# A change to a kernel

A Trainium2 kernel in raw Bass. Each change is traced through the code before it is run; then its result is given, and at the end why.

## The inputs

From the reference program:

~~~python
D_MODEL = 1024
BATCH = 1
SEQ = 128
DEPTH = 2
DEC_BATCH = 1
DEC_SEQ = 128
PAST_LEN = 128
GRID_W = 64
D_CONV = 512
N_HEADS = 8
HEAD_DIM = 64
V_DIM = 2 * HEAD_DIM
ATTN_W = N_HEADS * V_DIM
AXIS_DIM = HEAD_DIM // 2
ROPE_BASE = 10000.0
Q_BLOCK = 128
D_FF = 2816
N_EXPERTS = 8
TOP_K = 2
D_FF_EXPERT = 1408
N_DENSE = (DEPTH + 1) // 2
N_MOE = DEPTH // 2
ALPHA = (2 * DEPTH) ** 0.25
BETA = (8 * DEPTH) ** -0.25
LN_EPS = 1e-5
D_IN = 3 * D_CONV + 3 * ATTN_W + 2 * D_MODEL
IN_SPLITS = [D_CONV, 2 * D_CONV, 3 * D_CONV, 3 * D_CONV + ATTN_W, 3 * D_CONV + 2 * ATTN_W,
             3 * D_CONV + 3 * ATTN_W, 3 * D_CONV + 3 * ATTN_W + D_MODEL]
kernel_name = 'hybrid_diffusion_conv_diffattn_step'
_drawn_inputs = setup_inputs
def setup_inputs(seed: int = 0) -> dict:
    key = jax.random.key(seed)
    ks = iter(jax.random.split(key, 40))
    def nrm(shape, scale):
        return jax.random.normal(next(ks), shape, jnp.float32) * scale
    d = D_MODEL
    return {
        'x_prompt': nrm((BATCH, SEQ, d), 1.0),
        'x_sample': nrm((DEC_BATCH, DEC_SEQ, d), 1.0),
        'cache_k': nrm((DEC_BATCH, DEPTH, N_HEADS, PAST_LEN, V_DIM), 1.0),
        'cache_v': nrm((DEC_BATCH, DEPTH, N_HEADS, PAST_LEN, V_DIM), 1.0),
        'c': nrm((DEC_BATCH, d), 1.0),
        'c_ctx': nrm((d,), 1.0),
        'ln_in_g': 1.0 + nrm((d,), 0.02),
        'ln_in_b': nrm((d,), 0.02),
        'ada_w': nrm((DEPTH, d, 6 * d), 0.5 * d ** -0.5),
        'ada_b': nrm((DEPTH, 6 * d), 0.02),
        'w_in': nrm((DEPTH, d, D_IN), d ** -0.5),
        'conv_w': nrm((DEPTH, 3, D_CONV), 0.5),
        'conv_b': nrm((DEPTH, D_CONV), 0.02),
        'w_conv_out': nrm((DEPTH, D_CONV, d), D_CONV ** -0.5),
        'lam_q1': nrm((DEPTH, HEAD_DIM), 0.1),
        'lam_k1': nrm((DEPTH, HEAD_DIM), 0.1),
        'lam_q2': nrm((DEPTH, HEAD_DIM), 0.1),
        'lam_k2': nrm((DEPTH, HEAD_DIM), 0.1),
        'subln_g': 1.0 + nrm((DEPTH, V_DIM), 0.02),
        'w_attn_out': nrm((DEPTH, ATTN_W, d), ATTN_W ** -0.5),
        'w_out': nrm((DEPTH, d, d), BETA * d ** -0.5),
        'ln1_g': 1.0 + nrm((DEPTH, d), 0.02),
        'ln1_b': nrm((DEPTH, d), 0.02),
        'ln2_g': 1.0 + nrm((DEPTH, d), 0.02),
        'ln2_b': nrm((DEPTH, d), 0.02),
        'ffn_w_gate': nrm((N_DENSE, d, D_FF), d ** -0.5),
        'ffn_w_up': nrm((N_DENSE, d, D_FF), d ** -0.5),
        'ffn_w_down': nrm((N_DENSE, D_FF, d), BETA * D_FF ** -0.5),
        'moe_router': nrm((N_MOE, d, N_EXPERTS), d ** -0.5),
        'moe_w_gate': nrm((N_MOE, N_EXPERTS, d, D_FF_EXPERT), d ** -0.5),
        'moe_w_up': nrm((N_MOE, N_EXPERTS, d, D_FF_EXPERT), d ** -0.5),
        'moe_w_down': nrm((N_MOE, N_EXPERTS, D_FF_EXPERT, d), BETA * D_FF_EXPERT ** -0.5),
    }
def setup_inputs(seed=0):
    import zlib
    import numpy as np
    out = dict(_drawn_inputs(seed))
    spreads = {}
    factors = {'ln_in_b': 2.677,
     'conv_b': 31.312,
     'lam_q1': 7.013,
     'lam_k1': 8.0,
     'lam_q2': 6.765,
     'lam_k2': 8.0,
     'subln_g': 39.687,
     'ln_in_g': 2.774}
    for name, (base, spread) in spreads.items():
        noise = np.random.default_rng([zlib.crc32(name.encode()), seed]).standard_normal(out[name].shape)
        drawn = base * np.exp(spread * noise) if base else spread * noise
        out[name] = __import__('jax').numpy.asarray(drawn.astype(out[name].dtype))
    for name, factor in factors.items():
        out[name] = (out[name] * factor).astype(out[name].dtype)
    return out
~~~

## The kernel

This version passes the check below. Parts that the changes do not touch are left out, as marked.

~~~python
import math
from contextlib import ExitStack
import concourse.bass as bass
from concourse import mybir
F32 = mybir.dt.float32
F32R = mybir.dt.float32r
ALU = mybir.AluOpType
ACT = mybir.ActivationFunctionType
AX_X = mybir.AxisListType.X
P = 128
D = 1024
KD = D // P
T = 128
G = 2
DEPTH = 2
# ... lines 16 to 22 left out
NE = 8
DENSE_PARTS = 2816 // FF
COL = 512
D_IN = 6656
IN_BLOCKS = D_IN // COL
ADA_BLOCKS = 6 * D // COL
QUAD = 4
# ... lines 30 to 33 left out
ALPHA = (2 * DEPTH) ** 0.25
EPS = 1e-5
SCALE = HD ** -0.5
SLOTS = 3
PARTS = 4
UNIT = 1024
DOWN = [(0, 4), (4, 8), (8, 11)]
CHUNKS = len(DOWN)
PER_EXPERT = 2 * CHUNKS + len(DOWN)
JOBS = HEADS * G
IDLE = 8
PASSES = NE + 3
B_GB, B_GC, B_U, B_Q, B_K, B_V, B_GCONV, B_GATTN = 0, 1, 2, 3, 5, 7, 9, 11
# ... lines 47 to 49 left out
def program(nc, a, out):
    with ExitStack() as ctx:
        def sb(name, shape, dt=F32):
            return ctx.enter_context(nc.sbuf_tensor(name, shape, dt))
        def sem(name):
            return ctx.enter_context(nc.semaphore(name))
# ... lines 56 to 67 left out
        ident = sb("ident", [P, P])
# ... lines 69 to 78 left out
        st = sb("st", [P, G, 2, 6])
        mv = sb("mv", [P, G, 2])
        sd = sb("sd", [P, G + 1])
        rstd = sb("rstd", [P, G])
# ... lines 83 to 96 left out
        rs = sb("rs", [P, 8, G])
        one_hot = sb("one_hot", [P, G, NE])
        before = sb("before", [P, P])
# ... lines 100 to 110 left out
        bank = [ctx.enter_context(nc.psum_tensor(f"bank{i}", [P, COL], F32)) for i in range(8)]
        x_rows = nc.dram_tensor("x_rows", [(PASSES + 1) * P, D], F32, kind="Internal").ap()
        gate_rows = nc.dram_tensor("gate_rows", [2 * DEPTH, G, D], F32, kind="Internal").ap()
# ... lines 114 to 117 left out
        gate_bc = [[flat[:, b * 1024:(b + 1) * 1024] for b in bs] for bs in ((B_K, B_K + 1), (B_U, B_GATTN + 1))]
        h = flat[:, B_GCONV * 1024:B_GCONV * 1024 + G * FF].rearrange("p (g f) -> p g f", g=G)
        tokens = flat[:, B_K * 1024:(B_K + 2) * 1024].rearrange("p (g d) -> p g d", g=G)
        slot_no = cache[:, 0, 0, :]
        last_terms = cache[:, 0, 3:3 + 2 * G, :].rearrange("p (i g) t -> p i g t", i=2)
# ... lines 123 to 128 stand in the diff
        p_buf = att[:, 1024:1536].rearrange("p (b k) -> p b k", b=2)
        pT_buf = att[:, 1536:2048].rearrange("p (b k) -> p b k", b=2)
        vec_rows, bias_rows, c_rows = (flat[:, 12288 + i * P:12288 + (i + 1) * P] for i in range(3))
        ln_gb = [flat[:, b * 1024:(b + 2) * 1024].rearrange("p (w d) -> p w d", w=2) for b in (B_GCONV, 0, 0, 0, 0)]
# ... lines 133 to 154 left out
        raw_in = [[sem(f"raw_in{i}_{u}") for u in range(2)] for i in range(SLOTS)]
        hi_done = sem("hi_done")
        lo_done = sem("lo_done")
        parts_free = sem("parts_free")
        in_out0 = sem("in_out0")
        in_out1 = sem("in_out1")
        ld_vec, ld_x, ld_small, ld_lam = sem("ld_vec"), sem("ld_x"), sem("ld_small"), sem("ld_lam")
        ld_c, ld_cache, ld_ln = sem("ld_c"), sem("ld_cache"), sem("ld_ln")
        stored, kv_kept = sem("stored"), sem("kv_kept")
        ident_ok, const_ok = sem("ident_ok"), sem("const_ok")
        pool_s, dve_s, act_s = sem("pool_s"), sem("dve_s"), sem("act_s")
        c_zero, c_t, silu_ok, cond_zero, ada_sum, ada_out = (
            sem(n) for n in ("c_zero", "c_t", "silu_ok", "cond_zero", "ada_sum", "ada_out"))
        vec_t, vec_ok = sem("vec_t"), sem("vec_ok")
        stats_ok, std_ok, nmr_ok, xhat_ok, x_ok = (sem(n) for n in ("stats_ok", "std_ok", "nmr_ok", "xhat_ok", "x_ok"))
        group_out = sem("group_out")
        ada_cols, ada_kept, coef_ok = sem("ada_cols"), sem("ada_kept"), sem("coef_ok")
        xhat_t, mod_act, mod_dve, mod_hi, mod_ok = (sem(n) for n in ("xhat_t", "mod_act", "mod_dve", "mod_hi", "mod_ok"))
        gcu_ok, conv_t, conv_f, conv_hi, conv_ok = (
            sem(n) for n in ("gcu_ok", "conv_t", "conv_f", "conv_hi", "conv_ok"))
        conv_out = sem("conv_out")
        lam_dot, lam_exp, roped = sem("lam_dot"), sem("lam_exp"), sem("roped")
        j_qk, j_qkT, j_s, j_max, j_exp, j_p, j_pT, j_pTc, j_o, j_oc, j_sq = (
            sem(n) for n in ("j_qk", "j_qkT", "j_s", "j_max", "j_exp", "j_p", "j_pT", "j_pTc", "j_o", "j_oc", "j_sq"))
        j_s0 = sem("j_s0")
        osd_ok, on_ok, oT_t, oT_hi, oT_ok = (sem(n) for n in ("osd_ok", "on_ok", "oT_t", "oT_hi", "oT_ok"))
        merged, m_t, m_hi, m_ok = (sem(n) for n in ("merged", "m_t", "m_hi", "m_ok"))
        gate_t, gate_row, gate_kept = sem("gate_t"), sem("gate_row"), sem("gate_kept")
        gate_in = [sem("gate_in0"), sem("gate_in1")]
        g_silu, h_ok, hT_t, hT_hi_ok, hT_ok = (sem(n) for n in ("g_silu", "h_ok", "hT_t", "hT_hi_ok", "hT_ok"))
# ... lines 185 to 190 stand in the diff
        xt_t, xt_ok, mask_ok, pos_mm, plan_ok, rows_ok = (sem(n) for n in ("xt_t", "xt_ok", "mask_ok", "pos_mm", "plan_ok", "rows_ok"))
        rows_zero, x_sent, x_in, gx_t, gx_hi, gx_ok = (sem(n) for n in ("rows_zero", "x_sent", "x_in", "gx_t", "gx_hi", "gx_ok"))
        y_ok, y_sent, y_kept, y_gated = (sem(n) for n in ("y_ok", "y_sent", "y_kept", "y_gated"))
        y_in = [[sem(f"y_in{i}_{g}") for g in range(G)] for i in range(2)]
        idle_zero, r_col, r_max, r_exp = (sem(n) for n in ("idle_zero", "r_col", "r_max", "r_exp"))
# ... lines 196 to 256 left out
        def multiplied(eng, q, s, unit=PARTS - 1):
            eng.wait_ge(parts_free, q * (PARTS * SLOTS) + (PARTS * s + unit + 1 + PARTS))
        block = ctx.enter_context(nc.Block())
        @block.sync
        def _(sp):
# ... lines 262 to 302 left out
            def y_store(p, done):
                sp.wait_ge(y_ok, p * 2 + 2)
                sp.dma_start(y_rows[bass.ds(p * P, P), :], y_slot).then_inc(done, 16)
# ... lines 306 to 325 left out
            last_pass = sp.value_load(plan[0:1, 0:1], min_val=NE - 1, max_val=PASSES - 1)
# ... lines 327 to 330 left out
            for half in range(2):
                for g, done in enumerate((fin_ok, x_ok)):
                    sp.wait_ge(done, 2 * DEPTH * g + half + 1)
                    sp.dma_start(out[g][0][:, half * COL:(half + 1) * COL], x[:, g, half * COL:(half + 1) * COL]).then_inc(stored, 16)
            sp.wait_ge(kv_kept, 64 * DEPTH)
            sp.wait_ge(stored, 16 * 2 * G)
        @block.gpsimd
        def _(pool):
            n_self = [0]
            def then(ins):
                n_self[0] += 1
                ins.then_inc(pool_s, 1)
                pool.wait_ge(pool_s, n_self[0])
# ... lines 344 to 348 left out
            pool.sem_inc(ident_ok, 1)
# ... lines 350 to 354 left out
            pool.sem_inc(const_ok, 1)
# ... lines 356 to 359 left out
            pool.dma_start(bias_rows[0:DEPTH * 6 * KD, :], a["ada_b"].rearrange("l (n p) -> (l n) p", p=P)).then_inc(ld_vec, 16)
# ... lines 361 to 378 left out
            pool.sem_inc(const_ok, 1)
# ... lines 380 to 382 left out
            def load_ln(n):
                g, b = [(a["ln_in_g"], a["ln_in_b"]), (a["ln1_g"][0], a["ln1_b"][0]), (a["ln2_g"][0], a["ln2_b"][0]),
                        (a["ln1_g"][1], a["ln1_b"][1]), (a["ln2_g"][1], a["ln2_b"][1])][n]
                pool.dma_start(ln_gb[n][:, 0, :], g.unsqueeze(0).to_broadcast([P, D])).then_inc(ld_ln, 16)
                pool.dma_start(ln_gb[n][:, 1, :], b.unsqueeze(0).to_broadcast([P, D])).then_inc(ld_ln, 16)
            def make_x(n):
# ... lines 389 to 393 left out
                pool.sem_inc(x_ok, 1)
            for l in range(DEPTH):
# ... lines 396 to 417 left out
                for n in (2 * l, 2 * l + 1):
                    if n % 2:
                        pool.wait_ge(merged, 2 * l + 2)
                    for g in range(G):
                        pool.dma_start(gate_bc[n % 2][g], gate_rows[n, g:g + 1, :].to_broadcast([P, D])).then_inc(gate_in[n % 2], 16)
# ... lines 423 to 438 left out
            pool.wait_ge(ld_ln, 32 * 2 * DEPTH)
            for i in range(2 * G):
                pool.wait_ge(gx_t, i + 2)
                g = i // 2
                then(pool.tensor_tensor(x[:, g, :], x[:, g, :] if i % 2 else xhat[:, g, :], ln_gb[3][:, i % 2, :],
                                        ALU.add if i % 2 else ALU.mult))
            pool.sem_inc(x_ok, 1)
            load_ln(4)
            pool.wait_ge(y_kept, 16)
            pool.wait_ge(rows_go, 1)
            for g in range(G):
# ... lines 450 to 455 stand in the diff
            def then(ins):
                act_n[0] += 1
                ins.then_inc(act_s, 1)
                act.wait_ge(act_s, act_n[0])
            def hi(q, s, units=range(PARTS), kind=FULL):
                for unit in units:
                    at, n = cut(kind, unit)
# ... lines 463 to 466 left out
                    at += half * 2 * UNIT
                    nc.scalar.activation(w_hi[:, unit, 0:n], raw[:, r, at:at + n], ACT.Copy).then_inc(hi_done, 1)
            def ln_std(n, g):
                act.wait_ge(stats_ok, G * n + g + 1)
                nc.scalar.activation(sd[:, g:g + 1], mv[:, g, 1:2], ACT.Sqrt, bias=eps_c[:, 0:1]).then_inc(std_ok, 1)
            def ln_scale(n, g):
# ... lines 473 to 475 left out
                for half in range(2):
                    at = slice(half * COL, (half + 1) * COL)
                    nc.scalar.activation(xhat[:, g, at], x[:, g, at], ACT.Identity, bias=nmr[:, g:g + 1], scale=rstd[:, g:g + 1])\
                        .then_inc(xhat_ok, 1)
            def modulate(n, g):
                act.wait_ge(xhat_t, 2 * (G * n + g) + 1)
                for k in range(4):
                    ins = nc.scalar.activation(modulated[:, g, k, :], bank[4 * g][:, k * T:(k + 1) * T], ACT.Identity,
                                               bias=modB[:, n, k, g:g + 1], scale=modA[:, n, k, g:g + 1])
                ins.then_inc(mod_act, 1)
            def modulated_hi(n, g, half):
# ... lines 487 to 489 left out
                at = slice(4 * half, 4 * half + 4)
                nc.scalar.activation(xT_hi[:, at, g, :], modulated[:, g, at, :], ACT.Copy).then_inc(mod_hi, 1)
# ... lines 492 to 513 left out
            def ada_copy(i):
# ... lines 515 to 517 left out
                nc.scalar.activation(ada_rows[:, ROWS_AT[i], :], bank[ADA][:, :], ACT.Copy).then_inc(ada_out, 1)
            def gates_in_rows(l):
                act.wait_ge(gate_t, l + 1)
                nc.scalar.activation(ada_rows[0:KD, 0, :], bank[0][0:KD, :], ACT.Copy).then_inc(gate_row, 1)
            def expert(q, ec, last):
                for j in range(PER_EXPERT):
# ... lines 524 to 527 left out
                    if j in (2, 4, 6):
                        c = j // 2 - 1
                        k0, k1 = DOWN[c]
                        act.wait_ge(hT_t, ec * CHUNKS + (c + 1))
                        for g in range(G):
                            ins = nc.scalar.activation(hT_hi[:, k0:k1, g, :],
                                                       bank[2 + g][:, 0:(k1 - k0) * T].rearrange("p (k t) -> p k t", t=T),
                                                       ACT.Copy)
# ... lines 536 to 538 left out
                    if j in (0, 2, 4):
                        n = WIDE[j // 2]
                        multiplied(act, q + j // SLOTS, j % SLOTS)
# ... lines 542 to 544 left out
            def gathered(p):
                for i in range(2):
                    act.wait_ge(gx_t, p + 1)
                    nc.scalar.activation(xT_hi[:, 4 * i:4 * i + 4, 0, :], four(bank[i]), ACT.Copy).then_inc(gx_hi, 1)
            def one_pass(q, p, last):
                for j in range(PER_EXPERT):
                    nq, ns, n = q + (j + 1) // SLOTS, (j + 1) % SLOTS, (KINDS + [FULL])[j + 1]
                    ahead = j < PER_EXPERT - 1 or not last
                    if j in (3, 5, 7):
                        c = (j - 3) // 2
                        k0, k1 = DOWN[c]
                        act.wait_ge(hT_t, (p + DENSE_PARTS) * CHUNKS + (c + 1))
                        nc.scalar.activation(hT_hi[:, k0:k1, 0, :], bank[4 + c % 2][:, 0:(k1 - k0) * T].rearrange("p (k t) -> p k t", t=T),
                                             ACT.Copy).then_inc(hT_hi_ok, 1)
                    if ahead:
                        hi(nq, ns, (0, 1), n)
                    if j == 2 and last:
                        act.wait_ge(back_t, 1)
                        nc.scalar.activation(last_selT, bank[5][:, 0:G * P].rearrange("p (g t) -> p g t", g=G), ACT.Copy)\
# ... lines 564 to 588 stand in the diff
                        nc.scalar.activation(h[:, 0, c * COL:c * COL + n], bank[c % 2][:, 0:n], ACT.Silu).then_inc(g_silu, 1)
            act.wait_ge(c_zero, 1)
            act.dma_start(c_rows[0:KD, :], a["c_ctx"].rearrange("(n p) -> n p", p=P)).then_inc(ld_c, 16)
            act.dma_start(c_rows[KD:2 * KD, :], a["c"][0].rearrange("(n p) -> n p", p=P)).then_inc(ld_c, 16)
# ... lines 593 to 596 left out
            at = G * (QUAD - 1)
            nc.scalar.activation(cond_st[:, :, at:at + G], cond[:, :, :].rearrange("p g k -> p k g"), ACT.Copy).then_inc(silu_ok, 1)
# ... lines 599 to 604 left out
            for l in range(DEPTH):
# ... lines 606 to 617 left out
                def evacuated(pos):
                    b, banks = ORDER_IN[pos], in_banks(pos)
                    multiplied(act, *slot(l, pos))
                    if b < B_GCONV:
                        if b == B_V:
                            act.wait_ge(x_ok, 2 * l + 1)
                        nc.scalar.activation(blk(b, 0), banks[0][:, :], ACT.Copy).then_inc(in_out0, 1)
# ... lines 625 to 627 left out
                def conv_part(c):
                    act.wait_ge(conv_f, KC * l + c + 1)
                    nc.scalar.activation(hT_hi[:, c, :, :], conv_res(c), ACT.Copy).then_inc(conv_hi, 1)
                def qk_kept(j):
# ... lines 632 to 635 left out
                    nc.scalar.activation(qkT[:, j % 2, 0:n], bank[QK][:, 0:n], ACT.Copy).then_inc(j_qkT, 1)
# ... lines 637 to 651 left out
                def heads_std(half):
                    act.wait_ge(j_sq, JOBS * l + JOBS // 2 * (half + 1))
                    at = slice(JOBS // 2 * half, JOBS // 2 * (half + 1))
                    nc.scalar.activation(osd[:, at], osq[:, at], ACT.Sqrt, bias=eps_c[:, 0:1], scale=1.0 / VD).then_inc(osd_ok, 1)
                def heads_turned(some):
                    for i in some:
                        act.wait_ge(oT_t, 4 * l + i + 1)
                        k0 = 4 - 4 * (i // 2)
                        nc.scalar.activation(hT_hi[:, k0:k0 + 4, i % 2, :], four(bank[i]), ACT.Copy,
                                             scale=sublng[:, l:l + 1]).then_inc(oT_hi, 1)
# ... lines 662 to 709 left out
                else:
                    act.wait_ge(slot_mm, 1)
                    nc.scalar.activation(slot_no, bank[3][:, P:2 * P], ACT.Copy).then_inc(slot_ok, 1)
# ... lines 713 to 718 left out
                    nc.scalar.activation(rs[:, 2, :], rs[:, 2, :], ACT.Exp).then_inc(r_exp, 1)
                    act.sem_inc(y_sent, 16)
                    for i, picked in enumerate((sel_half, gx_t)):
                        act.wait_ge(picked, 1)
                        nc.scalar.activation(xT_hi[:, 4 * i:4 * i + 4, 0, :], four(bank[i]), ACT.Copy).then_inc(gx_hi, 1)
                    one_pass(q0, 0, False)
                    act.wait_ge(plan_ok, 1)
                    last_pass = act.value_load(plan[0:1, 0:1], min_val=NE - 1, max_val=PASSES - 1)
# ... lines 727 to 732 left out
                    act.wait_ge(rstd_ok, 1)
                    nc.scalar.activation(before[:, :], ident[:, :], ACT.Copy, scale=rstd[:, 0:1]).then_inc(diag_ok, 1)
# ... lines 735 to 738 left out
        def _(dve):
            dve_n = [0]
            V = nc.vector
            def then(ins):
                dve_n[0] += 1
                ins.then_inc(dve_s, 1)
                dve.wait_ge(dve_s, dve_n[0])
            def lo(q, s, units=range(PARTS), kind=FULL):
                for unit in units:
                    at, n = cut(kind, unit)
# ... lines 749 to 753 left out
            def statistics(g):
                for half in range(2):
                    ins = V.bn_stats(st[:, g, half, :], x[:, g, half * COL:(half + 1) * COL])
                then(ins)
                V.bn_aggr(mv[:, g, :], st[:, g, :, :].rearrange("p a b -> p (a b)")).then_inc(stats_ok, 1)
# ... lines 759 to 774 left out
            def modulated_rests(n, g, half):
                dve.wait_ge(mod_hi, 2 * (G * n + g) + half + 1)
                at = slice(4 * half, 4 * half + 4)
                V.tensor_tensor(xT_lo[:, at, g, :], modulated[:, g, at, :], xT_hi[:, at, g, :].bitcast(F32), ALU.subtract)\
                    .then_inc(mod_ok, 1)
            def residual_norm(n, q):
# ... lines 781 to 785 left out
                def added(g, half):
                    at = slice(half * COL, (half + 1) * COL)
# ... lines 788 to 831 left out
            def expert(q, ec, last):
                for j in range(PER_EXPERT):
# ... lines 834 to 837 left out
                    if j in (2, 4, 6):
                        c = j // 2 - 1
                        k0, k1 = DOWN[c]
                        dve.wait_ge(hT_hi_ok, ec * CHUNKS + (c + 1))
# ... lines 842 to 848 left out
                    if j in (1, 3, 5):
                        c, n = j // 2, WIDE[j // 2]
                        multiplied(dve, q + j // SLOTS, j % SLOTS)
                        dve.wait_ge(g_silu, ec * CHUNKS + (c + 1))
# ... lines 853 to 856 left out
            def route():
# ... lines 858 to 873 left out
                dve.sem_inc(mask_ok, 1)
                then(V.tensor_tensor(rs[:, 2, :], rs[:, 1, :], rs[:, 0, :], ALU.subtract))
                dve.sem_inc(r_max, 1)
# ... lines 877 to 889 left out
            def places():
# ... lines 891 to 911 left out
                V.tensor_scalar(row_no[:, :, :], row_f[:, :, :], float(NE * P), None, ALU.add).then_inc(rows_ok, 1)
            def passes():
# ... lines 914 to 916 left out
                for i in range(PASSES - NE):
                    then(V.scalar_tensor_tensor(out=chosen, in0=rank, scalar=float(i), in1=wide[:, 0, NE:2 * NE], op0=ALU.is_equal, op1=ALU.mult))
                    then(V.tensor_tensor_reduce(out=junk, in0=chosen, in1=iota[:, :], scale=1.0, scalar=float(NE), op0=ALU.mult,
                                                op1=ALU.add, accum_out=plan_f[:, NE + i:NE + i + 1]))
                then(V.tensor_copy(plan[:, :], plan_f[:, :]))
                dve.sem_inc(plan_ok, 1)
                then(V.tensor_scalar(off[:, 0:1], plan_f[:, 0:1], -float(P), float(NE * P + 1), ALU.mult, ALU.add))
                then(V.tensor_scalar(last_rel[:, :, :], row_f[:, :, :], off[:, 0:1], None, ALU.add))
            def gathered(p, halves=range(2)):
                for i in halves:
                    dve.wait_ge(gx_hi, p * 2 + (i + 1))
                    V.tensor_tensor(xT_lo[:, 4 * i:4 * i + 4, 0, :], four(bank[i]),
                                    xT_hi[:, 4 * i:4 * i + 4, 0, :].bitcast(F32), ALU.subtract).then_inc(gx_ok, 1)
            def back_selected():
                dve.wait_ge(slot_ok, 1)
                for i in range(2):
                    for g in range(G):
                        ins = V.tensor_scalar(last_terms[:, i, g, :], slot_no, last_rel[:, i, g:g + 1], rs[:, 3 + i, g:g + 1],
                                              ALU.is_equal, ALU.mult)
                then(ins)
                V.tensor_tensor(last_sel, last_terms[:, 0], last_terms[:, 1], ALU.add).then_inc(back_sel, 1)
            def one_pass(q, p, last, between={}):
                for j in range(PER_EXPERT):
                    nq, ns, n = q + (j + 1) // SLOTS, (j + 1) % SLOTS, (KINDS + [FULL])[j + 1]
                    ahead = j < PER_EXPERT - 1 or not last
                    if j in (3, 5, 7):
                        c = (j - 3) // 2
                        k0, k1 = DOWN[c]
                        dve.wait_ge(hT_hi_ok, (p + DENSE_PARTS) * CHUNKS + (c + 1))
                        V.tensor_tensor(hT_lo[:, k0:k1, 0, :], bank[4 + c % 2][:, 0:(k1 - k0) * T].rearrange("p (k t) -> p k t", t=T),
                                        hT_hi[:, k0:k1, 0, :].bitcast(F32), ALU.subtract).then_inc(hT_ok, 1)
                    if ahead:
                        lo(nq, ns, (0, 1), n)
                    if j == 7 and not last:
                        gathered(p + 1)
                    if ahead:
# ... lines 953 to 958 stand in the diff
                        c, n = j // 2, WIDE[j // 2]
                        multiplied(dve, q + j // SLOTS, j % SLOTS)
# ... lines 961 to 998 stand in the diff
                t4 = [rope_t[:, i * 256:(i + 1) * 256].rearrange("p (m c i) -> p m c i", c=2, i=16) for i in range(4)]
                cos = rope[:, 0, :].rearrange("p (c i) -> p c i", c=2).unsqueeze(1).to_broadcast([P, 8, 2, 16])
                sin = rope[:, 1, :].rearrange("p (c i) -> p c i", c=2).unsqueeze(1).to_broadcast([P, 8, 2, 16])
# ... lines 1002 to 1008 left out
            def rotate_sums(b):
                x1, x2, t4, _, _ = rotated(b)
                V.tensor_tensor(x1, t4[0], t4[1], ALU.subtract)
                then(V.tensor_tensor(x2, t4[2], t4[3], ALU.add))
# ... lines 1013 to 1017 left out
            def ada_keep(i, cols):
                b0, b1 = GROUPS[i]
                l, v, at = b0 // ADA_BLOCKS, b0 % ADA_BLOCKS // 2, b0 % QUAD
                bias = biasT[:, 4 * b0:4 * b1].rearrange("p (b c) -> p b c", c=4).unsqueeze(3).to_broadcast([P, b1 - b0, 4, G])
                then(V.tensor_tensor(adaT[:, l, v:v + (b1 - b0) // 2, :, :].rearrange("p v (h c) g -> p (v h) c g", h=2),
                                     cols.rearrange("p (c b g) -> p b c g", b=QUAD, g=G)[:, at:at + b1 - b0], bias, ALU.add))
                dve.sem_inc(ada_kept, 1)
# ... lines 1025 to 1031 left out
            def coefficients(n):
# ... lines 1033 to 1039 left out
                dve.sem_inc(coef_ok, 1)
            coefficients(0)
            for l in range(DEPTH):
# ... lines 1043 to 1056 left out
                def evacuated(pos):
                    b = ORDER_IN[pos]
                    multiplied(dve, *slot(l, pos))
                    if b == B_V:
                        dve.wait_ge(x_ok, 2 * l + 1)
# ... lines 1062 to 1083 left out
                def heads_scaled(half):
                    at = slice(JOBS // 2 * half, JOBS // 2 * (half + 1))
# ... lines 1086 to 1088 left out
                    V.tensor_tensor(o, o, ors[:, at].unsqueeze(2).to_broadcast([P, 8, VD]), ALU.mult).then_inc(on_ok, 1)
                def heads_rests(some):
                    for i in some:
                        dve.wait_ge(oT_hi, 4 * l + i + 1)
                        k0 = 4 - 4 * (i // 2)
                        at = (slice(None), slice(k0, k0 + 4), i % 2, slice(None))
                        V.scalar_tensor_tensor(out=hT_lo[at], in0=four(bank[i]), scalar=sublng[:, l:l + 1],
                                               in1=hT_hi[at].bitcast(F32), op0=ALU.mult, op1=ALU.subtract).then_inc(oT_ok, 1)
# ... lines 1097 to 1103 left out
                def difference(j):
# ... lines 1105 to 1109 left out
                    V.scalar_tensor_tensor(out=p_buf[:, y, 0:n], in0=e_buf[:, y, 1, 0:n], scalar=rsum[:, r, 1:2],
                                           in1=e_buf[:, y, 0, 0:n], op0=ALU.mult, op1=ALU.add).then_inc(j_p, 1)
# ... lines 1112 to 1117 left out
                for tick in range(1, TICKS + 1):
                    pos, unit = divmod(tick - 1, PARTS)
                    if tick == 3:
# ... lines 1121 to 1123 left out
                        for i in range(2):
                            ins = V.tensor_tensor_reduce(out=lamv[:, 2 * i, :], in0=lamv[:, 2 * i, :], in1=lamv[:, 2 * i + 1, :],
                                                         scale=1.0, scalar=0.0, op0=ALU.mult, op1=ALU.add,
# ... lines 1127 to 1150 left out
                    if unit == 3 and pos - 1 in ROTATED:
                        rotate_sums(ORDER_IN[pos - 1])
                        dve.sem_inc(roped, 1)
                    if tick == GCU_AT:
# ... lines 1155 to 1157 left out
                        dve.sem_inc(gcu_ok, 1)
# ... lines 1159 to 1177 left out
                def merge(half):
# ... lines 1179 to 1182 left out
                    V.tensor_tensor(work[:, B_GCONV + half, :], work[:, B_GCONV + half, :], work[:, B_GATTN + half, :], ALU.add)\
                        .then_inc(merged, 1)
                def merged_rests(some):
                    for i in some:
                        dve.wait_ge(m_hi, 4 * l + i + 1)
                        at = (slice(None), slice(4 * (i // 2), 4 * (i // 2) + 4), i % 2, slice(None))
                        V.tensor_tensor(xT_lo[at], four(bank[i]), xT_hi[at].bitcast(F32), ALU.subtract).then_inc(m_ok, 1)
# ... lines 1190 to 1205 left out
                else:
# ... lines 1207 to 1211 left out
                    gathered(0, (1,))
                    lo(q0, 0, (3,))
                    one_pass(q0, 0, False, {2: passes, 4: gates})
                    last_pass = dve.value_load(plan[0:1, 0:1], min_val=NE - 1, max_val=PASSES - 1)
# ... lines 1216 to 1222 stand in the diff
                pe.matmul(o, hi, wh, start=start, stop=False)
                pe.matmul(o, lo, wh, start=False, stop=False)
                return pe.matmul(o, hi, wl, start=False, stop=stop)
            def unit_ready(q, s, unit):
# ... lines 1227 to 1229 left out
            def idle_products(n, b=2):
                for i in range(n):
                    ins = pe.matmul(bank[b][:, :], idle[:, 0:P], idle[:, :], start=i == 0, stop=i == n - 1)
                return ins
# ... lines 1234 to 1307 left out
            def expert(q, ec, start, last, norm):
                def transpose_h(c):
                    k0, k1 = DOWN[c]
                    pe.wait_ge(h_ok, ec * CHUNKS + (c + 1))
# ... lines 1312 to 1316 left out
                for j in range(2 * CHUNKS):
                    jq, js, c = q + j // SLOTS, j % SLOTS, j // 2
                    n = WIDE[c]
                    if j % 2 == 0:
                        if c:
                            pe.wait_ge(g_silu, ec * CHUNKS + c)
# ... lines 1323 to 1330 left out
                    else:
                        if c:
                            pe.wait_ge(hT_ok, ec * CHUNKS + c)
# ... lines 1334 to 1337 left out
                for d, (k0, k1) in enumerate(DOWN):
                    if d == 2:
                        pe.wait_ge(hT_ok, ec * CHUNKS + CHUNKS)
# ... lines 1341 to 1347 left out
            def gather(p):
                pe.wait_ge(x_in, p * 16)
                for k in range(KD):
                    ins = pe.transpose(bank[k // 4][:, (k % 4) * T:(k % 4 + 1) * T], x_slot[:, k * P:(k + 1) * P], ident[:, :])
                ins.then_inc(gx_t, 1)
            def one_pass(q, p, first, last):
                hc = (p + DENSE_PARTS) * CHUNKS
                def transpose_h(c):
                    k0, k1 = DOWN[c]
                    pe.wait_ge(h_ok, hc + (c + 1))
                    for k in range(k0, k1):
                        ins = pe.transpose(bank[4 + c % 2][:, (k - k0) * T:(k - k0 + 1) * T], h[:, 0, k * P:(k + 1) * P], ident[:, :])
                    ins.then_inc(hT_t, 1)
                for j in range(2 * CHUNKS):
# ... lines 1362 to 1374 left out
                    if j == 1 and last:
                        pe.wait_ge(back_sel, 1)
                        pe.wait_ge(hT_ok, hc)
                        for g in range(G):
                            ins = pe.transpose(bank[5][:, g * P:(g + 1) * P], last_sel[:, g, :], ident[:, :])
                        ins.then_inc(back_t, 1)
                    if j == 4 and last:
                        pe.wait_ge(back_ok, 1)
                    if j in (2, 4):
# ... lines 1384 to 1389 stand in the diff
                    for unit in rows(q + j // SLOTS, j % SLOTS, [bank[6:8]], hT_hi, hT_lo, k0, k1, d == 0, d == CHUNKS - 1):
                        pass
                    if d == 0:
                        transpose_h(CHUNKS - 1)
                        if not last:
                            pe.wait_ge(g_silu, hc + CHUNKS)
                            gather(p + 1)
            ACC = [bank[4:6], bank[6:8]]
            pe.sem_inc(parts_free, PARTS)
            pe.wait_ge(ident_ok, 1)
            pe.wait_ge(ld_c, 32)
            pe.transpose(bank[7][:, 0:P], c_rows, ident[:, :]).then_inc(c_t, 1)
            pe.wait_ge(silu_ok, 2)
            def ada_half(h):
# ... lines 1404 to 1409 left out
                at = G * (QUAD - 1 - v)
                for j in range(4):
                    c0 = 2 * seat_half * UNIT + j * COL
                    ins = pe.matmul(bank[ADA][32 * j:32 * j + 32, :], cond_st[:, 4 * half + j, at:at + 32], raw[:, r, c0:c0 + COL],
# ... lines 1414 to 1425 left out
            pe.transpose(bank[6][:, P:2 * P], bias_rows, ident[:, :]).then_inc(vec_t, 1)
# ... lines 1427 to 1434 left out
            for l in range(DEPTH):
# ... lines 1436 to 1564 left out
                if l:
                    pe.matmul(bank[3][:, P:2 * P], all_ones[:, :], before[:, :], start=True, stop=False)
                    pe.matmul(bank[3][:, P:2 * P], all_ones[:, :], ident[:, :], start=False, stop=True).then_inc(slot_mm, 1)
# ... lines 1568 to 1572 left out
                else:
# ... lines 1574 to 1593 left out
                    idle_products(IDLE, 0)
# ... lines 1595 to 1604 left out
                    idle_products(3, 0)
# ... lines 1606 to 1614 left out
                    one_pass(q0, 0, True, False)
                    pe.wait_ge(plan_ok, 1)
                    last_pass = pe.value_load(plan[0:1, 0:1], min_val=NE - 1, max_val=PASSES - 1)
                    with pe.Fori(1, last_pass) as p:
# ... lines 1619 to 1640 stand in the diff
        "conv_w", "conv_b", "w_conv_out", "lam_q1", "lam_k1", "lam_q2", "lam_k2", "subln_g", "w_attn_out", "w_out",
        "ln1_g", "ln1_b", "ln2_g", "ln2_b", "ffn_w_gate", "ffn_w_up", "ffn_w_down", "moe_router", "moe_w_gate",
        "moe_w_up", "moe_w_down"]
_OUTS = [(1, T, D), (1, T, D), (1, DEPTH, HEADS, T, VD), (1, DEPTH, HEADS, T, VD)]
# ... lines 1645 to 1666 left out
~~~

## The check

Each version is built for the chip and then run in the instruction-level simulator with its race detector on. The run must end, and the outputs must be finite and agree with the reference within bounds. A version can fail by a data race, a semaphore race, a deadlock, NaN or inf, wrong values, a read of memory that it has not written, or a refusal by the build. The simulator fills memory that was never written with NaN and refuses most reads of bytes that still belong to an earlier tile.

## Change 1, to the kernel above

~~~diff
--- before.py
+++ after.py
@@ -123,6 +123,7 @@
         last_sel, last_selT = cache[:, 1, 0:G, :], cache[:, 1, G:2 * G, :]
         first_sel = cache[:, 0, 1:1 + G, :]
         x_slot, y_slot = tokens[:, 0, :], tokens[:, 1, :]
+        last_y = [y_slot, h[:, 1, 0:2 * COL]]
         best_y = [flat[:, b * 1024:(b + 2) * 1024].rearrange("p (g d) -> p g d", g=G) for b in (B_Q, B_V)]
         att = flat[:, B_GATTN * 1024:(B_GATTN + 2) * 1024]
         e_buf = att[:, 0:1024].rearrange("p (b s k) -> p b s k", b=2, s=2)
@@ -185,6 +186,7 @@
         sel_ok, sel_half = sem("sel_ok"), sem("sel_half")
         back_sel, back_t, back_ok, rows_summed, back_mm = (
             sem(n) for n in ("back_sel", "back_t", "back_ok", "rows_summed", "back_mm"))
+        x_scaled, rows_added, last_gated = sem("x_scaled"), sem("rows_added"), sem("last_gated")
         slot_mm, slot_ok = sem("slot_mm"), sem("slot_ok")
         scaled_ok, rstd_ok, diag_ok, fin_mm, fin_ok = (sem(n) for n in ("scaled_ok", "rstd_ok", "diag_ok", "fin_mm", "fin_ok"))
         rows_go = sem("rows_go")
@@ -450,6 +452,12 @@
                 for i in range(2):
                     pool.indirect_dma_start(best_y[i][:, g, :], None, y_rows,
                                             bass.IndirectOffsetOnAxis(ap=row_no[:, i, g:g + 1], axis=0)).then_inc(y_in[i][g], 16)
+            pool.wait_ge(gate_in[1], 16 * G * 2)
+            for g in range(G):
+                pool.wait_ge(rows_summed, g + 1)
+                then(pool.tensor_tensor(best_y[0][:, g, :], best_y[0][:, g, :], gate_bc[1][g], ALU.mult))
+                pool.wait_ge(x_scaled, g + 1)
+                pool.tensor_tensor(x[:, g, :], x[:, g, :], best_y[0][:, g, :], ALU.add).then_inc(rows_added, 1)
         @block.scalar
         def _(act):
             act_n = [0]
@@ -564,25 +572,26 @@
                             .then_inc(back_ok, 1)
                     if j == 7 and not last:
                         gathered(p + 1)
-                    if j == 8:
-                        if last:
-                            act.wait_ge(y_kept, 16)
-                        else:
-                            act.wait_ge(y_sent, p * 16 + 16)
+                    if j == 8 and not last:
+                        act.wait_ge(y_sent, p * 16 + 16)
                         multiplied(act, q + j // SLOTS, j % SLOTS, 1)
                         nc.scalar.activation(y_slot[:, 0:COL], bank[6][:, :], ACT.Copy).then_inc(y_ok, 1)
                     if ahead:
                         hi(nq, ns, (2, 3), n)
-                    if j == 7 and last:
-                        for g in range(G):
-                            act.wait_ge(y_in[0][g], 16)
-                            nc.scalar.activation(best_y[0][:, g, :], best_y[0][:, g, :], ACT.Copy, scale=rs[:, 3, g:g + 1])\
-                                .then_inc(y_gated, 1)
-                    if j == 8:
+                    if j in (5, 6) and last:
+                        g = j - 5
+                        act.wait_ge(y_in[0][g], 16)
+                        nc.scalar.activation(best_y[0][:, g, :], best_y[0][:, g, :], ACT.Copy, scale=rs[:, 3, g:g + 1])\
+                            .then_inc(y_gated, 1)
+                    if j == 8 and not last:
                         multiplied(act, q + j // SLOTS, j % SLOTS)
                         nc.scalar.activation(y_slot[:, COL:2 * COL], bank[7][:, :], ACT.Copy).then_inc(y_ok, 1)
-                    if j == 4 and last:
+                    if j == 1 and last:
                         act.sem_inc(rows_go, 1)
+                    if j in (3, 4) and last:
+                        g = j - 3
+                        act.wait_ge(x_ok, 4)
+                        nc.scalar.activation(x[:, g, :], x[:, g, :], ACT.Copy, scale=ALPHA).then_inc(x_scaled, 1)
                     if j in (0, 2, 4):
                         c, n = j // 2, WIDE[j // 2]
                         multiplied(act, q + j // SLOTS, j % SLOTS)
@@ -953,6 +962,21 @@
                         lo(nq, ns, (2, 3), n)
                     if j == 0 and last:
                         back_selected()
+                    if j in (5, 6) and last:
+                        g = j - 5
+                        dve.wait_ge(y_in[1][g], 16)
+                        dve.wait_ge(y_gated, g + 1)
+                        V.scalar_tensor_tensor(out=best_y[0][:, g, :], in0=best_y[1][:, g, :], scalar=rs[:, 4, g:g + 1],
+                                               in1=best_y[0][:, g, :], op0=ALU.mult, op1=ALU.add).then_inc(rows_summed, 1)
+                    if j == 8 and last:
+                        dve.wait_ge(y_kept, 16)
+                        dve.wait_ge(gate_in[1], 16 * G * 2)
+                        for half in range(2):
+                            at = slice(half * COL, (half + 1) * COL)
+                            multiplied(dve, q + j // SLOTS, j % SLOTS, 2 * half + 1)
+                            for g in range(G):
+                                V.tensor_tensor(last_y[g][:, at], bank[6 + half][:, :], gate_bc[1][g][:, at], ALU.mult)\
+                                    .then_inc(last_gated, 1)
                     if j in between:
                         between[j]()
                     if j in (1, 3, 5):
@@ -961,38 +985,33 @@
                         dve.wait_ge(g_silu, (p + DENSE_PARTS) * CHUNKS + (c + 1))
                         hc = h[:, 0, c * COL:c * COL + n]
                         V.tensor_tensor(hc, hc, bank[2 + c % 2][:, 0:n], ALU.mult).then_inc(h_ok, 1)
-            def expert_residual_norm(n):
-                dve.wait_ge(gate_in[n % 2], 16 * G * (n // 2 + 1))
-                dve.wait_ge(x_ok, n + 1)
-                for g in range(G):
-                    dve.wait_ge(y_in[1][g], 16)
-                    dve.wait_ge(y_gated, g + 1)
-                    V.scalar_tensor_tensor(out=best_y[0][:, g, :], in0=best_y[1][:, g, :], scalar=rs[:, 4, g:g + 1],
-                                           in1=best_y[0][:, g, :], op0=ALU.mult, op1=ALU.add).then_inc(rows_summed, 1)
+            def expert_residual_norm():
+                gamma, beta = ln_gb[2 * DEPTH][:, 0, :], ln_gb[2 * DEPTH][:, 1, :]
+                halves = [slice(half * COL, (half + 1) * COL) for half in range(2)]
+                def inverse(g):
+                    dve.wait_ge(std_ok, G * 2 * DEPTH + g + 1)
+                    return V.reciprocal(rstd[:, g:g + 1], sd[:, g:g + 1])
+                def centred(g, half):
+                    return V.scalar_tensor_tensor(out=x[:, g, halves[half]], in0=bank[2 * g + half][:, :], scalar=mv[:, g, 0:1],
+                                                  in1=gamma[:, halves[half]], op0=ALU.subtract, op1=ALU.mult)
                 for g in range(G):
                     for half in range(2):
                         dve.wait_ge(back_mm, 2 * g + half + 1)
-                        at = slice(half * COL, (half + 1) * COL)
-                        ins = V.tensor_tensor(gate_bc[n % 2][g][:, at], bank[2 * g + half][:, :], gate_bc[n % 2][g][:, at], ALU.mult)
+                        ins = V.bn_stats(st[:, g, half, :], bank[2 * g + half][:, :])
+                        if g == 1 and half == 0:
+                            inverse(0).then_inc(rstd_ok, 1)
                     then(ins)
-                    then(V.scalar_tensor_tensor(out=x[:, g, :], in0=x[:, g, :], scalar=ALPHA, in1=gate_bc[n % 2][g],
-                                                op0=ALU.mult, op1=ALU.add))
-                    statistics(g)
+                    V.bn_aggr(mv[:, g, :], st[:, g, :, :].rearrange("p a b -> p (a b)")).then_inc(stats_ok, 1)
                 dve.wait_ge(ld_ln, 32 * (2 * DEPTH + 1))
-                for g in range(G):
-                    dve.wait_ge(std_ok, G * (n + 1) + g + 1)
-                    ins = V.reciprocal(rstd[:, g:g + 1], sd[:, g:g + 1])
-                    if g == 0:
-                        ins.then_inc(rstd_ok, 1)
-                    then(V.scalar_tensor_tensor(out=x[:, g, :], in0=x[:, g, :], scalar=mv[:, g, 0:1], in1=ln_gb[2 * DEPTH][:, 0, :],
-                                                op0=ALU.subtract, op1=ALU.mult))
-                    if g == 0:
-                        dve.sem_inc(scaled_ok, 1)
-                        continue
-                    for half in range(2):
-                        at = slice(half * COL, (half + 1) * COL)
-                        V.scalar_tensor_tensor(out=x[:, g, at], in0=x[:, g, at], scalar=rstd[:, g:g + 1], in1=ln_gb[2 * DEPTH][:, 1, at],
-                                               op0=ALU.mult, op1=ALU.add).then_inc(x_ok, 1)
+                for half in range(2):
+                    centred(0, half).then_inc(scaled_ok, 1)
+                dve.wait_ge(stats_ok, G * (2 * DEPTH + 1))
+                centred(1, 0)
+                then(centred(1, 1))
+                then(inverse(1))
+                for half in range(2):
+                    V.scalar_tensor_tensor(out=x[:, 1, halves[half]], in0=x[:, 1, halves[half]], scalar=rstd[:, 1:2],
+                                           in1=beta[:, halves[half]], op0=ALU.mult, op1=ALU.add).then_inc(x_ok, 1)
             def rotated(b):
                 v = blk(b, 1).rearrange("p (m c h i) -> p m c h i", c=2, h=2, i=16)
                 x1, x2 = v[:, :, :, 0, :], v[:, :, :, 1, :]
@@ -1216,7 +1235,7 @@
                     with dve.Fori(1, last_pass) as p:
                         one_pass(p * Q_EXPERT + q0, p, False)
                     one_pass(last_pass * Q_EXPERT + q0, last_pass, True)
-                    expert_residual_norm(3)
+                    expert_residual_norm()
         @block.tensor
         def _(pe):
             def mm3(o, hi, lo, wh, wl, start, stop):
@@ -1384,6 +1403,12 @@
                         transpose_h(c - 1)
                 for d, (k0, k1) in enumerate(DOWN):
                     j = 2 * CHUNKS + d
+                    if d == CHUNKS - 1 and last:
+                        for g in range(G):
+                            pe.wait_ge(rows_added, g + 1)
+                            for half in range(2):
+                                pe.matmul(bank[2 * g + half][:, :], ident[:, :], x[:, g, half * COL:(half + 1) * COL],
+                                          start=True, stop=False)
                     pe.wait_ge(hT_ok, hc + (d + 1))
                     if d == 0 and not first:
                         pe.wait_ge(y_ok, p * 2)
@@ -1619,22 +1644,17 @@
                         one_pass(p * Q_EXPERT + q0, p, False, False)
                     one_pass(last_pass * Q_EXPERT + q0, last_pass, False, True)
                     for g in range(G):
-                        pe.wait_ge(rows_summed, g + 1)
                         for half in range(2):
-                            o = bank[2 * g + half][:, :]
-                            pe.matmul(o, ident[:, :], best_y[0][:, g, half * COL:(half + 1) * COL], start=True, stop=False)
-                            if g == 0:
-                                pe.wait_ge(y_ok, last_pass * 2 + (half + 1))
-                            pe.matmul(o, last_selT[:, g, :], y_slot[:, half * COL:(half + 1) * COL], start=False, stop=True)\
-                                .then_inc(back_mm, 1)
+                            pe.wait_ge(last_gated, 2 * half + g + 1)
+                            pe.matmul(bank[2 * g + half][:, :], last_selT[:, g, :], last_y[g][:, half * COL:(half + 1) * COL],
+                                      start=False, stop=True).then_inc(back_mm, 1)
                     pe.wait_ge(ld_ln, 32 * (2 * DEPTH + 1))
                     for half in range(2):
                         pe.matmul(bank[4 + half][:, :], all_ones[0:1, :], ln_gb[2 * DEPTH][0:1, 1, half * COL:(half + 1) * COL],
                                   start=True, stop=False)
-                    idle_products(16, 6)
                     pe.wait_ge(diag_ok, 1)
-                    pe.wait_ge(scaled_ok, 1)
                     for half in range(2):
+                        pe.wait_ge(scaled_ok, half + 1)
                         pe.matmul(bank[4 + half][:, :], before[:, :], x[:, 0, half * COL:(half + 1) * COL], start=False, stop=True)\
                             .then_inc(fin_mm, 1)
 _INS = ["x_prompt", "x_sample", "cache_k", "cache_v", "c", "c_ctx", "ln_in_g", "ln_in_b", "ada_w", "ada_b", "w_in",
~~~

### Trace

1. Hunks in order.
 - `last_y = [y_slot, h[:, 1, 0:2 * COL]]`: new names over existing SBUF.
 - Three new semaphores: `x_scaled`, `rows_added`, `last_gated`.
 - Pool tail: multiplies `best_y[0]` by `gate_bc[1]`, then adds it into `x`.
 - Scalar `one_pass`: no `y_slot` writes in the last pass. `y_gated` moves from j=7 to j=5,6, `rows_go` from j=4 to j=1, and `x` is scaled by ALPHA at j=3,4.
 - Vector `one_pass`: `rows_summed` at j=5,6; bank 6/7 times gate into `last_y` at j=8.
 - `expert_residual_norm`: statistics and centring now read banks 0-3.
 - Tensor: ident times `x` into banks 0-3 before seat 8; selection matmuls close those groups; `idle_products(16,6)` goes; `scaled_ok` is counted per half.

2. Where does `last_y[1]` lie? `DENSE_PARTS` is used as a count of `FF` pieces of 2816 and `DOWN` ends at 11 blocks of 128, so FF = 1408. `h` starts at 9*1024 = 9216; `h[:, 1]` starts at 10624, and the new slice ends at 11648. `h[:, 0]` ends at 10624. `gate_bc[1]` is 2048-3072 and 12288-13312; `best_y` is 3072-5120 and 7168-9216; `tokens` is 5120-7168; `ln_gb[4]` is 0-2048. There is no overlap. The MoE passes use only `h[:, 0]`. Earlier users (merge, attention) precede the MoE through `merged` and `m_t`. Scratch views on left-out lines cannot be checked.

3. Does `rows_go` at j=1 release the gather too early? The gather reads `y_rows`. Pool first passes `pool.wait_ge(y_kept, 16)`, the store before the last pass. Earlier stores are covered by Scalar's `y_sent` wait, p*16+16, taken at j=8 of each pass that is not last. The destinations, blocks 3-4 and 7-8, are not named in the printed part of the last pass before the gather. Ordered.

4. Can Scalar hang at j=5 on `y_in[0][0]`? That needs `y_kept`, hence sync reaching its store. By that point Scalar has run `hi` for seat 6 and Vector `lo` for seat 6, so with three slots the raw slots of seats 4, 5 and 6 are released; seats 7 and 8 can be loaded. Sync is not held by a slot, wherever the store sits. `rows_go` was incremented at j=1.

5. Vector at j=5 waits `y_gated` 1 before the multiply that gives the third `h_ok`. Tensor runs seat 6 on `hT_ok` hc+1, then `transpose_h(2)` waits. Scalar j=5 needs `hT_t` for c=1, transposed at Tensor j=4, so no cycle. At j=6 Scalar's `hi` for seat 7 needs seat 6 multiplied, which needs only earlier work. Vector j=6 gives `rows_summed` 2.

6. Tensor then waits `rows_added` 1 and 2 before seat 8. Pool needs `rows_summed` 1, 2 and `x_scaled` 1, 2. The latter come from Scalar j=3,4 after `x_ok` 4. Pool reaches `x_ok` 4 after `gx_t` up to 5 (i=3 waits i+2); the last pass is at least 7, so enough gathers have happened. Nothing here depends on seat 8.

7. Are `x` and `best_y` ordered? Pool's writes to `x` precede `x_ok` 4, then Scalar scales in place, then Pool adds behind `x_scaled`. `best_y[0]` goes DMA, Scalar (`y_in`), Vector (`y_gated`), Pool (`rows_summed`). Pool's multiply is inside `then`, which waits `pool_s` before the add. The Trainium skill warns that the Q7 cores are not synchronised by program order; here the wait is present, and the partitions match too.

8. Banks 0-3 at d=2. Last readers: Scalar Silu on bank 0 (c=2) and bank 1 (c=1); Vector on bank 2 (c=2) and bank 3 (c=1). Tensor has passed `transpose_h(2)`, which waits the third `h_ok`; that follows the last Silu and the last Vector multiply. Last-pass `gather(p + 1)` is skipped, so no write intervenes before the closing matmul. Each bank holds one group: `start=True` once, then `start=False`, as the Trainium skill's PSUM accumulation rule requires.

9. Vector j=8. `multiplied(..., 2 * half + 1)` gives unit 1 for bank 6 and unit 3 for bank 7, the same points Scalar used before (unit 1, then the default 3). `y_kept` protects `y_slot` from the store. `last_gated` counts 1 (half 0, g 0), 2 (0,1), 3 (1,0), 4 (1,1); Tensor's `2 * half + g + 1` asks 1, 3, 2, 4, each matching its tile. Each instruction has one PSUM input and one SBUF input.

10. Removed waits. `gate_in[1]` 64 = 16*G*2 is retaken by Pool and Vector. `x_ok` 4 is retaken by Scalar. Last-pass `y_ok` increments are gone; their only printed waiter beyond 2*last_pass is removed too, and Tensor d=0 asks exactly p*2.

11. The norm. `back_mm` 1..4 gates each `bn_stats`. `then(ins)` waits the second half before `bn_aggr`. `stats_ok` stood at 8; g=0 makes 9. After `bn_stats(1,0)`, `inverse(0)` waits `std_ok` 9, which Scalar gives on `stats_ok` 9, so no cycle. `centred(0, half)` reads `mv[:, 0]`: `std_ok` 9 implies that aggregate finished. `centred(1, ...)` follows an explicit `stats_ok` 10. `inverse(1)` waits `std_ok` 10 and is in `then`, as is `centred(1,1)`. Scalar's exact tail order is left out, but either order of its second `ln_std` and the `rstd_ok` wait runs.

12. Does `centred` overwrite `x` under Tensor's identity matmuls? Those are issued before the `back_mm` matmuls, and the Trainium skill states that matmuls complete in program order. `back_mm` closes it. `scaled_ok` 1 and 2 match the halves Tensor reads.

13. Final counts: `x_ok` becomes 5 and 6, as the output waits ask (4 + half + 1). Banks 4 and 5 were last read before `hT_ok`, taken by Tensor. Dropping the idle products changes no value that is read.

14. Arithmetic: ALPHA*x + gate*(w3*y0 + w4*y1) + sel*(gate*y_last). The gate depends on the column, and each group has its own gated tile, so it passes through the selection. Statistics and centring use the same sum in PSUM.

15. Forecast: no fault found. The riskiest new access is Tensor's early write of banks 0-3, closed by `pe.wait_ge(h_ok, hc + (c + 1))` with `rows_added`; second is the reuse of `h[:, 1]`, whose unseen aliases are a small remainder. A pass is expected.

Verdict before the run: it passes the check (chance of passing: 86 in 100).

### Result

The version passed the check. It also gave the right result on a Trainium2 chip.

## Why change 1 passed

A near version failed with a data race:

~~~text
RaceCondition: Single-core race (core 0)
READ(mv) without proper synchronization with prior op WRITE(mv) which is DVE instruction #1222, but this READ is only synchronized with DVE instructions through #1221.
Prior Instruction I-4935 : DVE BNStatsAggregate wait:S[dve_s]>=261 out=[dt.float32@mv_set+2:[[4, 128], [1, 2]]] in=[dt.float32@st_set+12:[[24, 128], [1, 12]]]  update:S[stats_ok]++1
[cut]
~~~

From that version to this one:

~~~diff
--- before.py
+++ after.py
@@ -1006,4 +1006,5 @@
                 for half in range(2):
                     centred(0, half).then_inc(scaled_ok, 1)
+                dve.wait_ge(stats_ok, G * (2 * DEPTH + 1))
                 centred(1, 0)
                 then(centred(1, 1))
~~~

The easiest place to break was the scalar operand of the second group's centring. `V.bn_aggr(mv[:, g, :], ...)` writes `mv` on the Vector engine, and `centred(1, 0)` reads `mv[:, 1, 0:1]` on the same engine. Program order does not make that read safe. The message shows it for this pair, and the Trainium skill's VectorE page warns that the per-op DRAIN does not make a same-engine read-after-write safe: such a pair on the Vector engine needs a wait or an explicit drain.

The line that keeps it right is `dve.wait_ge(stats_ok, G * (2 * DEPTH + 1))`. It asks for 2 * 5 = 10; four earlier norms of two groups leave 8, and the two new aggregates make 9 and 10.

The near version lacks only that line. Its message names a `BNStatsAggregate` writing `mv_set+2`, two elements per partition, which is group 1, with `update:S[stats_ok]++1`. The reader was synchronised through Vector instruction #1221, and the writer is #1222. The reader is cut from the message; `centred(1, 0)` is the first read of group 1's `mv` that the added wait guards, and with that wait alone the version passes. Group 0 needs no such line, because `inverse(0)` waits for `std_ok` 9, which Scalar gives only after `stats_ok` 9.

What the near version would do on a chip is not run. The same page says one intervening Vector instruction removed the staleness it measured, and two `centred(0, half)` instructions stand between.

The trace in hindsight. The forecast was right. Step 11 decided it: "`centred(1, ...)` follows an explicit `stats_ok` 10" is the very line the near version lacks, and its counts 8, 9 and 10 recount correctly. The closing step ranked other accesses as riskier: banks 0-3 and the reuse of `h[:, 1]`. Those also held.

Step 2 left unseen aliases of `h[:, 1]` open. Step 3 assumed which store raises `y_kept`, since that line is left out; step 4 left open where Sync issues it, and step 11 left Scalar's tail order open. The pass settles these for the checker. The chip result was right as well, though one right run does not prove every ordering.

To carry over. When a rewrite of a Vector statistics chain lets a per-partition scalar be read without waiting for its aggregate, check for a semaphore wait that covers that exact write, counted per group, even when both instructions are on the same engine.
